# A change to a kernel

A Trainium2 kernel in Tile for eight cores. Each change is traced through the code before it is run; then its result is given, and at the end why.

## The inputs

From the reference program:

~~~python
D_MODEL = 2048
BATCH = 1
SEQ = 1024
DEPTH = 1
MIX_WIDTH = D_MODEL
LRU_WIDTH = MIX_WIDTH // 2
LRU_BLOCKS = 8
LRU_BLOCK_DIM = LRU_WIDTH // LRU_BLOCKS
CONV_WIDTH = 4
LRU_C = 8.0
ATT_WIDTH = MIX_WIDTH - LRU_WIDTH
ATT_HEADS = 8
HEAD_DIM = ATT_WIDTH // ATT_HEADS
KV_LATENT = 256
IDX_HEADS = 16
IDX_DIM = 64
INDEX_TOPK = 256
Q_BLOCK = 128
REL_BUCKETS = 32
REL_MAX_DIST = 128
EPS = 1e-6
IN_SIZES = (
    LRU_WIDTH,
    LRU_WIDTH,
    ATT_HEADS * HEAD_DIM,
    KV_LATENT,
    ATT_WIDTH,
    IDX_HEADS * IDX_DIM,
    IDX_DIM,
    IDX_HEADS,
)
IN_COLS = sum(IN_SIZES)
IN_SPLITS = tuple(int(v) for v in np.cumsum(IN_SIZES)[:-1])
kernel_name = "hymba_rglru_dsa_hybrid"
_drawn_inputs = setup_float32
def setup_float32(seed: int = 0) -> dict:
    key = jax.random.key(0)
    ks = jax.random.split(key, 20)
    f32 = jnp.float32
    nrm = lambda k, shape, scale: jax.random.normal(k, shape, f32) * scale
    a0 = jax.random.uniform(ks[9], (DEPTH, LRU_WIDTH), f32, 0.9, 0.999)
    s0 = a0 ** (1.0 / LRU_C)
    lam = jnp.log(s0) - jnp.log1p(-s0)
    return {
        "x": nrm(ks[0], (BATCH, SEQ, D_MODEL), 1.0),
        "norm_g": 1.0 + nrm(ks[1], (DEPTH, D_MODEL), 0.02),
        "w_in": nrm(ks[2], (DEPTH, D_MODEL, IN_COLS), D_MODEL ** -0.5),
        "conv_w": nrm(ks[3], (DEPTH, CONV_WIDTH, LRU_WIDTH), CONV_WIDTH ** -0.5),
        "conv_b": nrm(ks[4], (DEPTH, LRU_WIDTH), 0.01),
        "lru_wa": nrm(ks[5], (DEPTH, LRU_BLOCKS, LRU_BLOCK_DIM, LRU_BLOCK_DIM), LRU_BLOCK_DIM ** -0.5),
        "lru_ba": nrm(ks[6], (DEPTH, LRU_WIDTH), 0.01),
        "lru_wx": nrm(ks[7], (DEPTH, LRU_BLOCKS, LRU_BLOCK_DIM, LRU_BLOCK_DIM), LRU_BLOCK_DIM ** -0.5),
        "lru_bx": nrm(ks[8], (DEPTH, LRU_WIDTH), 0.01),
        "lru_lambda": lam,
        "ckv_norm_g": 1.0 + nrm(ks[10], (DEPTH, KV_LATENT), 0.02),
        "idx_k_norm_g": 1.0 + nrm(ks[11], (DEPTH, IDX_DIM), 0.02),
        "idx_k_norm_b": nrm(ks[12], (DEPTH, IDX_DIM), 0.01),
        "w_uk": nrm(ks[13], (DEPTH, ATT_HEADS, HEAD_DIM, KV_LATENT), HEAD_DIM ** -0.5),
        "w_uv": nrm(ks[14], (DEPTH, ATT_HEADS, KV_LATENT, HEAD_DIM), KV_LATENT ** -0.5),
        "w_out": nrm(ks[15], (DEPTH, MIX_WIDTH, D_MODEL), MIX_WIDTH ** -0.5),
        "rel_bias": nrm(ks[16], (REL_BUCKETS, ATT_HEADS), 0.5),
        "final_norm_g": 1.0 + nrm(ks[17], (D_MODEL,), 0.02),
    }
def setup_float32(seed=0):
    import zlib
    import numpy as np
    out = dict(_drawn_inputs(seed))
    spreads = {}
    factors = {'norm_g': 4.841,
     'conv_b': 10.77,
     'lru_ba': 64.0,
     'lru_bx': 64.0,
     'ckv_norm_g': 8.0,
     'idx_k_norm_g': 8.0,
     'idx_k_norm_b': 8.0,
     'final_norm_g': 8.002}
    for name, (base, spread) in spreads.items():
        noise = np.random.default_rng([zlib.crc32(name.encode()), seed]).standard_normal(out[name].shape)
        drawn = base * np.exp(spread * noise) if base else spread * noise
        out[name] = __import__('jax').numpy.asarray(drawn.astype(out[name].dtype))
    for name, factor in factors.items():
        out[name] = (out[name] * factor).astype(out[name].dtype)
    return out
def setup_inputs():
    return {k: jnp.asarray(v).astype(jnp.bfloat16) for k, v in setup_float32(0).items()}
~~~

## The kernel

This version passes the check below.

~~~python
import math
from contextlib import ExitStack
import ml_dtypes
import numpy as np
import concourse.bass as bass
from concourse.replica_groups import get_cc_xor_peer_info
from concourse import mybir
F32 = mybir.dt.float32
BF = mybir.dt.bfloat16
H16 = mybir.dt.float16
A = mybir.AluOpType
ACT = mybir.ActivationFunctionType
NEG = -1.0e30
EPS = 1e-6
S, D, K16 = 1024, 2048, 16
TOPK = 256
PLAN = ((1, 1), (2, 0), (2, 0), (2, 1), (1, 1), (2, 1))
NS2 = 4
NS4 = 6
SHARD = ("core_a", "core_b", "hbm")
def input_shard_spec():
    return {
        "conv_w": (None, None, SHARD),
        "conv_b": (None, SHARD),
        "lru_wa": (None, SHARD, None, None),
        "lru_ba": (None, SHARD),
        "lru_wx": (None, SHARD, None, None),
        "lru_bx": (None, SHARD),
        "lru_lambda": (None, SHARD),
    }
def _t5_bucket(dist):
    n = np.maximum(dist, 0)
    nf = np.maximum(n, 1).astype(np.float32)
    large = 16 + (np.log(nf / np.float32(16)) / np.float32(math.log(8.0)) * np.float32(16)).astype(np.int32)
    return np.where(n < 16, n, np.minimum(large, 31))
def _tables():
    bf = ml_dtypes.bfloat16
    i = np.arange(128)
    tbl = np.zeros((15, 128, 128), np.float32)
    for dlt in range(15):
        dd = dlt - 7
        tbl[dlt] = np.where(8 * (127 - i[None, :]) + dd <= 8 * i[:, None], 0.0, NEG)
    m = np.arange(256)
    oh = np.zeros((32, 15, 256), np.float32)
    for dlt in range(15):
        b = _t5_bucket(8 * (m - 127) - (dlt - 7))
        oh[b, dlt, m] = 1.0
    st = np.zeros((8, 128, 16), np.float32)
    for j in range(8):
        n = (8 * i + j + 1).astype(np.float64)
        st[j, :, 0] = 1.0 / n
        st[j, :, 1] = -np.sqrt(np.maximum(TOPK - 1, 0) / np.maximum(n - TOPK + 1, 1)) - 1e-3
        st[j, :, 2] = np.sqrt(np.maximum(n - TOPK, 0) / TOPK) + 1e-3
        st[j, :, 3] = np.where(n <= TOPK, -1.0e29, 0.0)
    st[:, :, 4:7] = (st[:, :, 2:3] - st[:, :, 1:2]) / 3
    st[:, :, 8:11] = np.arange(1, 4)
    st[:, :, 12:16] = 1024.5 - 2 * TOPK
    st[:, :, 12] = 1024.5 - TOPK
    return tbl.astype(bf), oh.reshape(32, 15 * 256).astype(bf), st
def kernel(tc, ins, outs, dbg=None):
    nc = tc.nc
    pid = nc.partition_id()
    G = [list(range(8))]
    x, w_in = ins["x"][0], ins["w_in"][0]
    out = outs[0][0]
    tbl_np, oh_np, st_np = _tables()
    tbl_d = nc.inline_tensor(tbl_np, name="c_tbl")
    oh_d = nc.inline_tensor(oh_np, name="c_oh")
    st_d = nc.inline_tensor(st_np, name="c_st")
    id_d = nc.inline_tensor(np.eye(128, dtype=np.float32), name="c_id")
    fl_d = nc.inline_tensor(np.ascontiguousarray(np.eye(128, dtype=np.float32)[::-1]), name="c_fl")
    v_d = nc.dram_tensor("v_bias", [8, 8, 256], BF)
    def dump(name, ap):
        if dbg is not None and name in dbg:
            nc.sync.dma_start(out=dbg[name][:, :], in_=ap)
    with ExitStack() as es:
        P = es.enter_context(tc.tile_pool(name="sb", bufs=1))
        PS = es.enter_context(tc.psum_pool(name="ps", bufs=1))
        def t(shape, dt, name, tag=None, bufs=1):
            return P.tile(shape, dt, name=name, tag=tag or name, bufs=bufs)
        def big(name):
            return PS.tile([128, 1024], F32, name=name, tag="big", bufs=2)
        def small(name, shape=(128, 512), dt=F32):
            return PS.tile(list(shape), dt, name=name, tag="small", bufs=4)
        V, AC, PO, TE = nc.vector, nc.scalar, nc.gpsimd, nc.tensor
        xT = t([128, K16, S], BF, "xT", tag="bigA")
        wv = w_in.rearrange("(k p) c -> p k c", p=128)
        x_own = t([128, D], BF, "x_own")
        idf = t([128, 128], F32, "idf")
        flf = t([128, 128], F32, "flf")
        flh = t([128, 128], H16, "flh")
        flb = t([128, 128], BF, "flb")
        g16 = t([16, 128], BF, "g16")
        rows8 = t([8, 128], BF, "rows8")
        cb = t([128, 8, 128], BF, "cb")
        st = t([128, 16], F32, "st")
        oh = t([32, 2048], BF, "oh", tag="acc")
        relb = t([32, 8], BF, "relb")
        gck = t([128, 256], BF, "gck")
        gik = t([128, 2, 64], BF, "gik")
        bik = t([128, 2, 64], BF, "bik")
        wax = t([128, 2, 128], BF, "wax")
        w_uk = t([128, 8, 256], BF, "w_uk")
        w_uv = t([128, 8, 2, 128], BF, "w_uv")
        k_src = t([128, 256], BF, "k_src")
        k_all = t([128, 8, 256], BF, "k_all")
        rr_src = t([128, 128], F32, "rr_src")
        rr_il = t([128, 8, 128], F32, "rr_all")
        qi_src = t([128, 8, 2, 128], BF, "qi_src", tag="qix", bufs=2)
        qi_all = t([128, 8, 2, 128], BF, "qi_all", tag="qix", bufs=2)
        c_src = t([128, 512], H16, "c_src")
        c_all = t([128, 8, 512], H16, "c_all")
        q_src = t([128, 8, 128], H16, "q_src", tag="s2", bufs=NS2)
        q_all = t([128, 8, 128], H16, "q_all")
        gb_src = t([128, 8, 128], H16, "gb_src", tag="s2", bufs=NS2)
        gb_all = t([128, 8, 128], H16, "gb_all")
        ya_src = t([128, 8, 128], H16, "ya_src", tag="s2", bufs=NS2)
        ya_all = t([128, 8, 128], H16, "ya_all")
        idh = t([128, 128], H16, "idh")
        idb = t([128, 128], BF, "idb")
        ones = t([128, 128], F32, "ones")
        nhalf = t([128, 2], F32, "nhalf")
        phalf = t([128, 1], F32, "phalf")
        gT = t([128, 16], F32, "gT")
        lru_s = t([128, 8], F32, "lru_s")
        hba = t([128, 2], F32, "hba")
        sp4 = t([128, 1], F32, "sp4")
        nsp4 = t([128, 1], F32, "nsp4")
        Wlo = t([128, K16, 208], BF, "Wlo", tag="Wlo")
        junk = t([128, D], BF, "junk", tag="o4")
        wA = [t([128, 4, 464], BF, f"wA{c}", tag="s4w", bufs=16) for c in range(4)]
        W16 = [t([128, 4, 464], H16, f"W16_{c}", tag="s4w", bufs=16) for c in range(4)]
        wB = [t([128, K16, 128], BF, f"wB{n}", tag="s4w", bufs=16) for n in range(4)]
        xg = xT[:].bitcast(H16)
        SY = nc.sync
        E = mybir.EngineType
        with tc.manual_schedule(engines={E.PE, E.DVE, E.Activation, E.Pool, E.SP}):
            PO.dma_start(out=g16[:], in_=ins["norm_g"][0].rearrange("(k p) -> k p", p=128))
            PO.dma_start(out=idf[:], in_=id_d[:, :])
            PO.dma_start(out=flf[:], in_=fl_d[:, :])
            PO.dma_start(out=rows8[0:4, :], in_=ins["conv_w"][0])
            PO.dma_start(out=rows8[4:5, :], in_=ins["conv_b"][:, :])
            PO.dma_start(out=rows8[5:6, :], in_=ins["lru_ba"][:, :])
            PO.dma_start(out=rows8[6:7, :], in_=ins["lru_bx"][:, :])
            PO.dma_start(out=rows8[7:8, :], in_=ins["lru_lambda"][:, :])
            def load_xT(k):
                SY.dma_start_transpose(out=xT[:, k, :], in_=x[:, k * 128:(k + 1) * 128])
            for c in range(4):
                ks = slice(4 * c, 4 * c + 4)
                SY.dma_start(out=wA[c][:, :, 0:128], in_=wv[:, ks, bass.ds(pid * 128 + 4352, 128)])
                load_xT(4 * c)
                SY.dma_start(out=wA[c][:, :, 128:208], in_=wv[:, ks, 5376:5456])
                SY.dma_start(out=wA[c][:, :, 208:464], in_=wv[:, ks, 3072:3328])
                for k in range(4 * c + 1, 4 * c + 4):
                    if k == 14:
                        SY.dma_start(out=x_own[:], in_=x.rearrange("(i j) d -> i j d", j=8)[:, bass.ds(pid, 1), :].rearrange("i j d -> i (j d)"))
                    load_xT(k)
            SY.dma_start(out=gck[:], in_=ins["ckv_norm_g"][0].partition_broadcast(128))
            for a in range(2):
                SY.dma_start(out=gik[:, a, :], in_=ins["idx_k_norm_g"][0].partition_broadcast(128))
                SY.dma_start(out=bik[:, a, :], in_=ins["idx_k_norm_b"][0].partition_broadcast(128))
            PO.dma_start(out=st[:], in_=st_d[bass.ds(pid, 1), :, :].rearrange("j q c -> q (j c)"))
            PO.dma_start(out=relb[:], in_=ins["rel_bias"][:, :])
            wcol = lambda n: wv[:, :, bass.ds(pid * 128 + (2048, 0, 1024, 3328)[n], 128)]
            for k in range(0, K16, 8):
                SY.dma_start(out=wB[1][:, k:k + 8, :], in_=wcol(1)[:, k:k + 8, :])
            SY.dma_start(out=cb[:], in_=tbl_d[bass.ds(7 - pid, 8), :, :].rearrange("r q i -> q r i"))
            SY.dma_start(out=oh[:], in_=oh_d[:, bass.ds((7 - pid) * 256, 2048)])
            SY.dma_start(out=wB[2][:], in_=wcol(2))
            V.memset(ones[:], 1.0)
            V.memset(nhalf[:], -0.5)
            V.memset(phalf[:], 0.5)
            V.tensor_copy(idb[:], idf[:])
            pg = small("pg", (128, 16), BF)
            TE.transpose(pg[:], g16[:], idb[0:16, 0:16])
            V.tensor_copy(gT[:], pg[:])
            V.tensor_copy(idh[:], idf[:])
            V.tensor_copy(flh[:], flf[:])
            V.tensor_copy(flb[:], flf[:])
            p_qi = big("p_qi")
            p_sh = small("p_sh")
            def scale_x(k):
                V.tensor_scalar(xg[:, k, :], xT[:, k, :], gT[:, k:k + 1], None, A.mult)
            for k in range(K16):
                w = wA[k // 4]
                wk, w16, wl = w[:, k % 4, :], W16[k // 4][:, k % 4, :], Wlo[:, k, :]
                V.tensor_scalar(w16, wk, gT[:, k:k + 1], None, A.mult)
                V.scalar_tensor_tensor(wl, wk[:, 0:208], gT[:, k:k + 1], w16[:, 0:208], A.mult, A.subtract)
                if k >= 3:
                    scale_x(k - 3)
                if k == 6:
                    pr8 = small("pr8", (128, 8), BF)
                    TE.transpose(pr8[:], rows8[:], idb[0:8, 0:8])
                    V.tensor_copy(lru_s[:], pr8[:])
                    V.tensor_scalar(hba[:], lru_s[:, 5:7], 0.5, None, A.mult)
                    AC.activation(sp4[:], lru_s[:, 7:8], ACT.Softplus, scale=-1.0)
                    V.tensor_scalar(sp4[:], sp4[:], 4.0, None, A.mult)
                    V.tensor_scalar(nsp4[:], sp4[:], -1.0, None, A.mult)
                own = xT[:, k, bass.ds(pid, 128, step=8)]
                TE.matmul(p_sh[:, 0:336], lhsT=own, rhs=w16[:, 128:464], start=(k == 0), stop=False)
                TE.matmul(p_sh[:, 0:80], lhsT=own, rhs=wl[:, 128:208], start=False, stop=(k == K16 - 1))
                for h in range(2):
                    ts = slice(512 * h, 512 * h + 512)
                    TE.matmul(p_qi[:, ts], lhsT=w16[:, 0:128], rhs=xT[:, k, ts], start=(k == 0), stop=False)
                for h in range(2):
                    ts = slice(512 * h, 512 * h + 512)
                    TE.matmul(p_qi[:, ts], lhsT=wl[:, 0:128], rhs=xT[:, k, ts], start=False, stop=(k == K16 - 1))
            recv = (k_all, qi_all, c_all, q_all, gb_all, ya_all, rr_il)
            for d in recv:
                PO.tensor_copy(d[:].rearrange("p r f -> p (r f)")[:, 0:16] if len(d.shape) == 3 else d[:, 0, 0, 0:16], xT[:, :, 0])
            cc_cm = tc.collective(replica_groups=G, shared_outs=[d[:] for d in recv], sems=7)
            cc = cc_cm.__enter__()
            def proj_part(n, ps, k0, k1):
                for k in range(k0, k1):
                    for h in range(2):
                        TE.matmul(ps[:, 512 * h:512 * h + 512], lhsT=wB[n][:, k, :], rhs=xg[:, k, 512 * h:512 * h + 512],
                                  start=(k == 0), stop=(k == K16 - 1))
            ssx = t([128, 2], F32, "ssx")
            emsx = t([128, 1], F32, "emsx")
            pw = t([128, 2], F32, "pw")
            dg = t([128, 128], F32, "dg")
            bst = t([128, 6], F32, "bst")
            bag = t([128, 2], F32, "bag")
            kr = t([128, 2], F32, "kr")
            kn = t([128, 2, 64], F32, "kn")
            knb = t([128, 2, 128], BF, "knb")
            cst = t([128, 2], F32, "cst")
            V.scalar_tensor_tensor(junk[:, 1024:2048], x_own[:, 1024:2048], 1.0, x_own[:, 1024:2048], A.mult, A.mult, accum_out=ssx[:, 1:2])
            AC.activation(junk[:, 0:1024], x_own[:, 0:1024], ACT.Square, accum_out=ssx[:, 0:1])
            qiv = [p_qi[:, 512 * h:512 * h + 512].rearrange("p (i s) -> p s i", s=8) for h in range(2)]
            AC.copy(qi_src[:, :, 0, 0:64], qiv[0])
            AC.copy(qi_src[:, :, 0, 64:128], qiv[1])
            V.tensor_scalar(ssx[:, 0:1], ssx[:, 0:1], ssx[:, 1:2], 1.0 / D, A.add, A.mult)
            V.tensor_scalar(emsx[:], ssx[:, 0:1], EPS, EPS, A.add, A.mult)
            V.bn_stats(bst[:], p_sh[:, 0:64])
            V.bn_aggr(bag[:], bst[:])
            V.tensor_scalar(kr[:, 0:1], bag[:, 1:2], emsx[:], None, A.add)
            PO.tensor_tensor(kr[:, 1:2], kr[:, 0:1], nhalf[:, 0:1], A.pow)
            V.tensor_scalar(pw[:, 0:1], ssx[:, 0:1], EPS, None, A.add)
            V.tensor_tensor(qi_src[:, :, 1, 0:64], qiv[0], qi_src[:, :, 0, 0:64], A.subtract)
            p_xa = big("p_xa")
            proj_part(1, p_xa, 0, 4)
            for a in range(2):
                V.tensor_scalar(kn[:, a, :], p_sh[:, 0:64], bag[:, 0:1], kr[:, 1:2], A.subtract, A.mult)
            AC.activation(junk[:, 0:256], p_sh[:, 80:336], ACT.Square, accum_out=cst[:, 0:1])
            V.tensor_tensor(kn[:], kn[:], gik[:], A.mult)
            V.tensor_tensor(kn[:], kn[:], bik[:], A.add)
            knf = kn[:].rearrange("p a b -> p (a b)")
            V.tensor_copy(knb[:, 0, :], knf)
            V.tensor_tensor(knb[:, 1, :], knf, knb[:, 0, :], A.subtract)
            p_kT = small("p_kT", (128, 256))
            for a in range(2):
                TE.matmul(p_kT[:, 128 * a:128 * a + 128], lhsT=knb[:, a, :], rhs=flb[:], start=True, stop=True)
            V.tensor_tensor(qi_src[:, :, 1, 64:128], qiv[1], qi_src[:, :, 0, 64:128], A.subtract)
            V.tensor_copy(k_src[:], p_kT[:])
            inc = cc.remote_dma_broadcast_einops(k_all[:], k_src[:], remote_sem=cc.sems[0], repeat="R p f -> S p R f")
            cc.wait_inc(cc.sems[0], inc, acquire=[k_all[:]])
            inc = cc.remote_dma_broadcast_einops(
                qi_all[:].rearrange("p r a b -> p r (a b)"), qi_src[:].rearrange("p r a b -> p r (a b)"),
                remote_sem=cc.sems[1], rearrange="R p S f -> S p R f")
            cc.wait_inc(cc.sems[1], inc, acquire=[qi_all[:]])
            V.tensor_scalar(pw[:, 1:2], cst[:, 0:1], 1.0 / 256, emsx[:], A.mult, A.add)
            PO.tensor_tensor(pw[:], pw[:], nhalf[:], A.pow)
            for k in range(13, 16):
                scale_x(k)
            V.tensor_scalar(dg[:], idf[:], pw[:, 0:1], None, A.mult)
            p_rr = small("p_rr", (128, 128))
            proj_part(1, p_xa, 4, 13)
            TE.matmul(p_rr[:], lhsT=ones[:], rhs=dg[:], start=True, stop=True)
            V.tensor_copy(rr_src[:], p_rr[:])
            inc = cc.remote_dma_broadcast_einops(rr_il[:], rr_src[:], remote_sem=cc.sems[6], repeat="R p f -> S p R f")
            cc.wait_inc(cc.sems[6], inc, acquire=[rr_il[:]])
            cn = junk[:, 1024:1280].bitcast(H16)
            V.scalar_tensor_tensor(cn, p_sh[:, 80:336], pw[:, 1:2], gck[:], A.mult, A.mult)
            vb = t([8, 2048], BF, "vb", tag="Wlo")
            for n in range(4):
                pv = small(f"pv{n}", (8, 512))
                TE.matmul(pv[:], lhsT=relb[:], rhs=oh[:, 512 * n:512 * n + 512], start=True, stop=True)
                AC.copy(vb[:, 512 * n:512 * n + 512], pv[:])
            proj_part(1, p_xa, 13, K16)
            wab = t([128, 16], F32, "wab")
            wsg = t([128, 16], F32, "wsg")
            AC.activation(wab[:], p_sh[:, 64:80], ACT.Abs)
            AC.activation(wsg[:], p_sh[:, 64:80], ACT.Sign)
            p_cT = small("p_cT", (128, 4, 128))
            TE.matmul(p_cT[:, 0:2, :], lhsT=flh[:], rhs=cn, start=True, stop=True)
            for ct in range(2):
                TE.matmul(p_cT[:, 2 + ct, :], lhsT=cn[:, ct * 128:ct * 128 + 128], rhs=flh[:], start=True, stop=True)
            V.tensor_copy(c_src[:], p_cT[:].rearrange("p a b -> p (a b)"))
            inc = cc.remote_dma_broadcast_einops(c_all[:], c_src[:], remote_sem=cc.sems[2], repeat="R p f -> S p R f")
            cc.wait_inc(cc.sems[2], inc, acquire=[c_all[:]])
            gates = [wB[0][:, 0, 0:1], wB[3][:, 0, 0:1], w_uk[:, 0, 0:1], wax[:, 0, 0:1], w_uv[:, 0, 0, 0:1]]
            for g in gates:
                PO.tensor_copy(g, qi_all[:, 7, 0, 0:1])
            SY.dma_start(out=w_uk[:], in_=ins["w_uk"][0].rearrange("h d c -> d h c"))
            SY.dma_start(out=wax[:, 0, :], in_=ins["lru_wa"][0, 0])
            SY.dma_start(out=wax[:, 1, :], in_=ins["lru_wx"][0, 0])
            SY.dma_start(out=wB[0][:], in_=wcol(0))
            SY.dma_start(out=wB[3][:], in_=wcol(3))
            SY.dma_start(out=w_uv[:], in_=ins["w_uv"][0].rearrange("h (t c) d -> c h t d", c=128))
            SY.dma_start(out=v_d[:, :, :].rearrange("h a m -> h (a m)"), in_=vb[:])
            LW = lambda name: t([128, 1024], F32, name, tag="s4w", bufs=16)
            ctmp, xc, av, om = LW("ctmp"), LW("xc"), LW("av"), LW("om")
            th = [LW("th0"), LW("th1")]
            bh = [t([128, 2, 8, 128], BF, f"bh{h}", tag="s4w", bufs=16) for h in range(4)]
            for h in range(8):
                bhd = SY.dma_start(out=bh[h // 2][:, h % 2, :, :], in_=bass.AP(v_d, h * 2048, [[1, 128], [256, 8], [1, 128]]))
            xa = t([128, 1027], F32, "xa", tag="xa")
            V.memset(xa[:, 0:3], 0.0)
            V.tensor_tensor(xa[:, 3:1027].rearrange("p (i r) -> p r i", r=8), p_xa[:].rearrange("p (i r) -> p r i", r=8), rr_il[:], A.mult)
        NR = 8
        acc = t([128, 1024], F32, "acc", tag="acc")
        xch = t([128, 1024], H16, "xch", tag="s2", bufs=NS2)
        LR = lambda name: t([128, 1024], F32, name, tag="s4", bufs=NS4)
        gfin = t([128, D], BF, "gfin", tag="Wlo")
        w_out, last = [], [bhd, bhd]
        def load_w_out(n):
            for k in range(len(w_out), len(w_out) + n):
                w = t([128, D], BF, f"wo{k}", tag="s4w", bufs=16)
                d = SY.dma_start(out=w[:], in_=ins["w_out"][0][128 * k:128 * k + 128, :])
                if len(last) >= 2:
                    tc.add_manual_dep(d.ins, last[-2].ins.name, mybir.DependencyInfo(mybir.DependencyClass.Sync, mybir.DependencyReason.DATA), reason="two loads in flight")
                last.append(d)
                w_out.append(w)
        L2 = lambda name: t([128, 1024], H16, name, tag="s2", bufs=NS2)
        flat = lambda a: a[:].rearrange("p a b -> p (a b)")
        p_ga = big("p_ga")
        ga, tha, gb, thb = L2("ga"), L2("tha"), L2("gb"), L2("thb")
        with tc.manual_schedule(engines={E.PE, E.DVE, E.Activation, E.Pool, E.SP}):
            def gate(n, h):
                pgt = small(f"p_gate{n}{h}")
                TE.matmul(pgt[:], lhsT=wax[:, n, :], rhs=xch[:, 512 * h:512 * h + 512], start=True, stop=True)
                AC.activation(th[n][:, 512 * h:512 * h + 512], pgt[:], ACT.Tanh, bias=hba[:, n:n + 1], scale=0.5)
            io8 = t([128, 8], F32, "io8")
            for n in range(8):
                PO.memset(io8[:, n:n + 1], float(n + 1))
            PO.tensor_scalar(ctmp[:], xa[:, 0:1024], lru_s[:, 0:1], lru_s[:, 4:5], A.mult, A.add)
            V.tensor_scalar(xc[:], xa[:, 1:1025], lru_s[:, 1:2], None, A.mult)
            for n in range(2, 4):
                V.scalar_tensor_tensor(xc[:], xa[:, n:n + 1024], lru_s[:, n:n + 1], xc[:], A.mult, A.add)
            PO.tensor_tensor(xc[:], xc[:], ctmp[:], A.add)
            def f_gates():
                for n in range(2):
                    gate(n, 0)
                    gate(n, 1)
                PO.tensor_scalar(th[1][:], th[1][:], 1.0, 1.0, A.add, A.mult)
                PO.tensor_tensor(th[1][:], th[1][:], xc[:], A.mult)
            def f_av():
                AC.activation(av[:], th[0][:], ACT.Exp, bias=nsp4[:], scale=nsp4[:])
                PO.tensor_tensor(om[:], av[:], av[:], A.mult)
            def f_decay():
                AC.activation(th[0][:], th[0][:], ACT.Tanh, bias=sp4[:], scale=sp4[:])
                PO.tensor_scalar(om[:], om[:], 1.0, 1.0, A.add, A.mult)
                PO.tensor_tensor(om[:], om[:], th[0][:], A.mult)
            fill = {
                2: lambda: V.tensor_copy(xch[:], xc[:]),
                3: f_gates,
                4: f_av,
                5: f_decay,
            }
            gsteps = [round(16 * n / 13) for n in range(14)]
            for s in range(8):
                R2 = [LR(f"R{2 * s + e}") for e in range(2)]
                for half in range(2):
                    rs = slice(4 * half, 4 * half + 4)
                    cs = slice(512 * half, 512 * half + 512)
                    pab = [small(f"sc{s}_{half}_{e}") for e in range(2)]
                    for n, (a, b) in enumerate(((0, 0), (1, 0), (0, 1))):
                        for e in range(2):
                            pr = slice(64 * e, 64 * e + 64)
                            TE.matmul(pab[e][:], lhsT=qi_all[pr, s, a, :], rhs=k_all[pr, rs, 128 * b:128 * b + 128],
                                      start=(n == 0), stop=(n == 2))
                    for e in range(2):
                        AC.activation(R2[e][:, cs], pab[e][:], ACT.Relu, scale=wab[:, 2 * s + e:2 * s + e + 1])
                    if 0 < 2 * s + half < 14:
                        proj_part(2, p_ga, gsteps[2 * s + half - 1], gsteps[2 * s + half])
                if s in fill:
                    fill[s]()
                for e in range(2):
                    hh = 2 * s + e
                    prev = flat(cb) if hh == 0 else acc[:]
                    V.scalar_tensor_tensor(acc[:], R2[e][:], wsg[:, hh:hh + 1], prev, A.mult, A.add)
                    if hh == 0:
                        cm = t([128, 1024], BF, "cm", tag="s2", bufs=NS2)
                        V.tensor_scalar(cm[:], flat(cb), -1.0, None, A.is_ge)
                    if hh == 12:
                        V.tensor_tensor(ga[:].rearrange("p (i r) -> p r i", r=8), p_ga[:].rearrange("p (i r) -> p r i", r=8), rr_il[:], A.mult)
            AC.activation(tha[:], ga[:], ACT.Tanh, scale=0.5)
            AC.activation(om[:], om[:], ACT.Sqrt)
            PO.tensor_scalar(tha[:], tha[:], 1.0, 0.25, A.add, A.mult)
            ksum = t([128, 2], F32, "ksum")
            M = LR("M")
            V.scalar_tensor_tensor(M[:], acc[:], 1.0, cm[:], A.mult, A.mult, accum_out=ksum[:, 0:1])
            V.scalar_tensor_tensor(M[:], M[:], 1.0, M[:], A.mult, A.mult, accum_out=ksum[:, 1:2])
            sc = t([128, 36], F32, "sc")
            mu, mm, sg, lo, hi, hib, wr, c1, nn = (sc[:, n:n + 1] for n in range(9))
            T4, c4, ind4, w0, w1, base = (sc[:, n:n + 3] for n in range(12, 36, 4))
            PO.tensor_scalar(mu, ksum[:, 0:1], st[:, 0:1], 1.0, A.mult, A.mult)
            PO.tensor_scalar(mm, mu, mu, 1 - 1e-4, A.mult, A.mult)
            PO.tensor_scalar(wr, mu, -1.0, mu, A.mult, A.max)
            PO.tensor_scalar(mu, wr, -2e-3, mu, A.mult, A.add)
            PO.tensor_scalar(wr, wr, 4e-3 / 3, 1.0, A.mult, A.mult)
            V.scalar_tensor_tensor(sg, ksum[:, 1:2], st[:, 0:1], mm, A.mult, A.subtract)
            PO.tensor_tensor(sg, sg, phalf[:], A.pow)
            V.scalar_tensor_tensor(lo, sg, st[:, 1:2], mu, A.mult, A.add)
            V.tensor_scalar(w0, st[:, 4:7], sg, wr, A.mult, A.add)
            V.tensor_scalar(T4[:, 0:2], st[:, 8:10], w0[:, 0:1], lo, A.mult, A.add)
            Sl = LR("Sl")
            PO.memset(om[:, 0:1], 1.0)
            PO.tensor_tensor(th[1][:], th[1][:], om[:], A.mult)
            PO.tensor_tensor(tha[:], tha[:], ga[:], A.mult)
            qabs = t([128, 8, 2, 128], H16, "qabs")
            PQ = {}
            def mm_qabs(n):
                pq = PQ[n] = small(f"pq{n}", (128, 4, 128))
                for e in range(2):
                    for ct in range(2):
                        TE.matmul(pq[:, 2 * e + ct, :], lhsT=w_uk[:, 2 * n + e, ct * 128:ct * 128 + 128], rhs=q_all[:, 2 * n + e, :], start=True, stop=True)
            def cp_qabs(n):
                AC.activation(qabs[:, 2 * n:2 * n + 2, :, :].rearrange("p h a b -> p (h a b)"), PQ[n][:].rearrange("p a b -> p (a b)"), ACT.Copy, scale=128 ** -0.5)
            def out_mm(half, src, c4):
                po = small(f"pout{half}{c4}")
                for k in range(8):
                    TE.matmul(po[:], lhsT=src[:, k, :], rhs=w_out[8 * half + k][:, 512 * c4:512 * c4 + 512], start=(k == 0), stop=(k == 7))
                return po
            def xres(c4):
                return xres2[c4 // 2][:, 512 * (c4 % 2):512 * (c4 % 2) + 512]
            def out_ya(c4):
                AC.copy(xres(c4), pouts[c4][:])
                add_x(c4)
            def add_x(c4):
                PO.tensor_tensor(xres(c4), xres(c4), x_own[:, 512 * c4:512 * c4 + 512], A.add)
            p_q = big("p_q")
            proj_part(0, p_q, 0, K16)
            p_gb = big("p_gb")
            proj_part(3, p_gb, 0, K16)
            def rec(n):
                if n == 2:
                    V.tensor_tensor_scan(th[1][:], av[:], th[1][:], 0.0, A.mult, A.add)
                elif n == 3:
                    V.tensor_tensor(ya_src[:].rearrange("p s i -> p i s"), tha[:].rearrange("p (i s) -> p i s", s=8),
                                    th[1][:].rearrange("p (i s) -> p i s", s=8), A.mult)
                    inc = cc.remote_dma_broadcast_einops(ya_all[:], ya_src[:], remote_sem=cc.sems[5], rearrange="R p S f -> S p R f")
                    cc.wait_inc(cc.sems[5], inc, acquire=[ya_all[:]])
                elif n == 1:
                    V.tensor_tensor(q_src[:], p_q[:].rearrange("p (i r) -> p r i", r=8), rr_il[:], A.mult)
                    inc = cc.remote_dma_broadcast_einops(q_all[:], q_src[:], remote_sem=cc.sems[3], rearrange="R p S f -> S p R f")
                    cc.wait_inc(cc.sems[3], inc, acquire=[q_all[:]])
                    V.tensor_scalar(Sl[:], acc[:], lo, None, A.subtract)
                elif n == 5:
                    V.tensor_tensor(gb[:].rearrange("p (r i) -> p r i", r=8), p_gb[:].rearrange("p (i r) -> p r i", r=8), rr_il[:], A.mult)
            load_w_out(K16)
            SY.dma_start(out=gfin[:], in_=ins["final_norm_g"][:].partition_broadcast(128))
            xres2 = [LR(f"xres{n}") for n in range(2)]
            PL = {}
            def e_bias(h):
                pl = PL[h] = big(f"pl{h}")
                for half in range(2):
                    TE.matmul(pl[:, 512 * half:512 * half + 512], lhsT=idb[:], rhs=bh[0][:, h, 4 * half:4 * half + 4, :], start=True, stop=False)
            def e_pl(h):
                pl = PL[h] if h < 2 else big(f"pl{h}")
                PL[h] = pl
                for half in range(2):
                    for ct in range(2):
                        TE.matmul(pl[:, 512 * half:512 * half + 512], lhsT=qabs[:, h, ct, :],
                                  rhs=c_all[:, 4 * half:4 * half + 4, 256 + 128 * ct:384 + 128 * ct], start=(ct == 0 and h > 1), stop=(ct == 1))
            for rd, (na, nv) in enumerate(PLAN):
                for n in range(na):
                    AC.activation(junk[:, 1024 * n:1024 * n + 1024], acc[:], ACT.Sign, bias=T4[:, n + 1:n + 2], scale=-1.0, accum_out=c4[:, n + 1:n + 2])
                if nv:
                    V.tensor_scalar(cm[:], acc[:], T4[:, 0:1], 0.0, A.is_lt, A.add, accum_out=c4[:, 0:1])
                if rd:
                    V.tensor_scalar(lo, nn, w1[:, 0:1], lo, A.mult, A.add)
                last_rd = rd == len(PLAN) - 1
                if last_rd:
                    V.tensor_tensor(hib, lo, w0[:, 0:1], A.add)
                else:
                    na1, nv1 = PLAN[rd + 1]
                    m = na1 + nv1
                    V.tensor_scalar(w1, w0, 1.0 / (1 + m), None, A.mult)
                    V.tensor_scalar(base[:, 0:m], st[:, 8:8 + m], w1[:, 0:1], lo, A.mult, A.add)
                rec(rd)
                V.scalar_tensor_tensor(ind4[:, 1 - nv:1 + na], c4[:, 1 - nv:1 + na], 0.0, st[:, 13 - nv:13 + na], A.add, A.is_le, accum_out=nn)
                if last_rd:
                    V.tensor_scalar(hi, nn, w0[:, 0:1], hib, A.mult, A.add)
                else:
                    V.scalar_tensor_tensor(T4[:, 1 - nv1:1 + na1], w0[:, 0:m], nn, base[:, 0:m], A.mult, A.add)
                    w0, w1 = w1, w0
                if rd == 3:
                    pouts = [out_mm(0, ya_all, c4) for c4 in range(2)]
                if rd == 2:
                    e_bias(0)
                    mm_qabs(0)
                    cp_qabs(0)
                    e_pl(0)
                if rd == 5:
                    out_ya(0)
                    e_bias(1)
                    e_pl(1)
                    mm_qabs(1)
                    pouts.append(out_mm(0, ya_all, 2))
            AC.activation(junk[:, 0:1024], acc[:], ACT.Sign, bias=hi, scale=-1.0, accum_out=c1)
            PO.tensor_scalar(c1, c1, 0.5, float(TOPK - 512), A.mult, A.add)
            PO.tensor_scalar(c1, c1, 1.0, 8.0, A.max, A.min)
            AC.activation(thb[:], gb[:], ACT.Tanh, scale=0.5)
            PO.tensor_scalar(thb[:], thb[:], 1.0, 1.0, A.add, A.mult)
            PO.tensor_tensor(flat(gb_src), thb[:], gb[:], A.mult)
            AC.copy(xres(1), pouts[1][:])
            cp_qabs(1)
            mm_qabs(2)
            inc = cc.remote_dma_broadcast_einops(gb_all[:], gb_src[:], remote_sem=cc.sems[4], rearrange="R p S f -> S p R f")
            cc.wait_inc(cc.sems[4], inc, acquire=[gb_all[:]])
            V.scalar_tensor_tensor(M[:], acc[:], hi, Sl[:], A.is_lt, A.mult)
            m8 = t([128, 8], F32, "m8")
            V.max(m8[:], M[:])
            V.tensor_scalar(m8[:], m8[:], 0.0, st[:, 3:4], A.max, A.add)
            oneh = t([128, 8], F32, "oneh")
            th_ = t([128, 1], F32, "theta")
            V.scalar_tensor_tensor(oneh[:], io8[:], c1, m8[:], A.is_equal, A.mult, accum_out=th_[:])
            mb = t([128, 1024], BF, "mb")
            V.tensor_scalar(mb[:], Sl[:], th_[:], NEG, A.is_lt, A.mult)
            dump("acc", acc[:]); dump("mb", mb[:])
            LMs = t([128, 2, 1024], F32, "LMs", tag="bigA")
            yb = t([128, 8, 128], H16, "yb", tag="q_all")
            PR, Z, DZ, PP, PT, OT, MX, PY = {}, {}, {}, {}, {}, {}, {}, {}
            def bm(h):
                return bh[h // 2][:, h % 2, :, :].rearrange("p r i -> p (r i)")
            def e_bm(h, eng):
                eng.tensor_tensor(bm(h), bm(h), mb[:], A.add)
            def e_ttr(h):
                MX[h] = t([128, 1], F32, f"mx{h}", tag="mx", bufs=4)
                V.tensor_tensor_reduce(LMs[:, h % 2, :], PL[h][:], bm(h) if h > 1 else mb[:], -1.0, 3.0e38, A.add, A.min, MX[h][:])
            def e_exp(h):
                PR[h] = t([128, 8, 128], H16, f"pr{h}", tag="s2", bufs=NS2)
                Z[h] = t([128, 1], F32, f"z{h}", tag="z", bufs=4)
                AC.activation(flat(PR[h]), LMs[:, h % 2, :], ACT.Exp, bias=MX[h][:], scale=-1.0, accum_out=Z[h][:])
            def e_norm(h):
                DZ[h] = t([128, 128], H16, f"dz{h}", tag="dz", bufs=2)
                V.reciprocal(Z[h][:], Z[h][:])
                V.tensor_scalar(DZ[h][:], idh[:], Z[h][:], None, A.mult)
            def e_pp(h):
                PT[h] = t([128, 8, 128], H16, f"pT{h}", tag="qix", bufs=2)
                for half in range(2):
                    pp = small(f"pp{h}{half}")
                    for r in range(4):
                        TE.matmul(pp[:, 128 * r:128 * r + 128], lhsT=PR[h][:, 4 * half + r, :], rhs=DZ[h][:], start=True, stop=True)
                    PP[h, half] = pp
            def e_pT(h, copy, half):
                copy(PT[h][:, 4 * half:4 * half + 4, :].rearrange("p a b -> p (a b)"), PP[h, half][:])
            def e_po(h):
                po = small(f"po{h}", (128, 2, 128))
                for ct in range(2):
                    for r in range(8):
                        TE.matmul(po[:, ct, :], lhsT=c_all[:, r, ct * 128:ct * 128 + 128], rhs=PT[h][:, r, :], start=(r == 0), stop=(r == 7))
                OT[h] = t([128, 2, 128], H16, f"oT{h}", tag="oT", bufs=2)
                AC.copy(OT[h][:], po[:])
            def e_py(h):
                if h < 7:
                    PY[0] = small(f"py{h}", (128, 2, 128))
                py = PY[0][:, h // 7, :]
                for ct in range(2):
                    TE.matmul(py, lhsT=w_uv[:, h, ct, :], rhs=OT[h][:, ct, :], start=(ct == 0), stop=(ct == 1))
                V.scalar_tensor_tensor(yb[:, h, :], py, 0.5, gb_all[:, h, :], A.mult, A.mult)
            e_ttr(0)
            e_exp(0)
            AC.copy(xres(2), pouts[2][:])
            cp_qabs(2)
            e_pl(2)
            mm_qabs(3)
            e_ttr(1)
            e_bm(2, V)
            for h in range(3, 8):
                e_bm(h, PO)
            for c4 in range(1, 3):
                add_x(c4)
            e_norm(0)
            for i in range(8):
                if 0 < i < 6:
                    e_pl(i + 2)
                e_pp(i)
                if i + 1 < 8:
                    e_exp(i + 1)
                if i + 2 < 8:
                    e_ttr(i + 2)
                e_pT(i, AC.copy, 0)
                e_pT(i, V.tensor_copy, 1)
                if i + 1 < 8:
                    e_norm(i + 1)
                if i == 0:
                    cp_qabs(3)
                if i > 0:
                    e_po(i - 1)
                if i == 7:
                    p_out = {n: big(f"p_out{n}") for n in (2, 3)}
                    for k in range(8):
                        TE.matmul(p_out[3][:, 0:512], lhsT=ya_all[:, k, :], rhs=w_out[k][:, 1536:2048], start=(k == 0), stop=False)
                if i > 1:
                    e_py(i - 2)
            p_out.update({n: small(f"p_out{n}") for n in range(2)})
            def out_yb(c4, k):
                TE.matmul(p_out[c4][:, 0:512], lhsT=yb[:, k, :],
                          rhs=w_out[8 + k][:, 512 * c4:512 * c4 + 512], start=(k == 0 and c4 < 3), stop=(k == 7))
            for c4 in range(4):
                out_yb(c4, 0)
            e_po(7)
            e_py(6)
            for k in range(1, 6):
                for c4 in range(4):
                    out_yb(c4, k)
                if k == 3:
                    e_py(7)
            dump("ya", flat(ya_all)); dump("yb", flat(yb))
            fs = t([128, 4], F32, "fs")
            fr = t([128, 1], F32, "fr")
            o_src = t([128, 4, 512], BF, "o_src", tag="acc")
            def times_g(c4, eng):
                xr = xres2[c4 // 2][:, 512 * (c4 % 2):512 * (c4 % 2) + 512]
                eng.tensor_tensor(xr, xr, gfin[:, 512 * c4:512 * c4 + 512], A.mult)
            for c4 in range(4):
                for k in range(6, 8):
                    out_yb(c4, k)
                V.tensor_tensor(xres(c4), p_out[c4][:, 0:512], xres(c4) if c4 < 3 else x_own[:, 1536:2048], A.add)
                AC.activation(junk[:, 512 * c4:512 * c4 + 512], xres2[c4 // 2][:, 512 * (c4 % 2):512 * (c4 % 2) + 512], ACT.Square, accum_out=fs[:, c4:c4 + 1])
                if c4 < 2:
                    times_g(c4, PO)
            times_g(2, V)
            V.tensor_reduce(fr[:], fs[:], mybir.AxisListType.X, A.add)
            V.tensor_scalar(fr[:], fr[:], 1.0 / D, EPS, A.mult, A.add)
            times_g(3, V)
            PO.tensor_tensor(fr[:], fr[:], nhalf[:, 0:1], A.pow)
            cc_cm.__exit__(None, None, None)
            o_big = t([128, 4, 8, 512], BF, "o_big", tag="bigA")
            ov = out.rearrange("(i r) c -> i r c", r=8)
            with tc.collective(replica_groups=G, shared_outs=[o_big[:]], sems=4) as oc:
                for c4 in range(4):
                    if c4 % 2:
                        AC.activation(o_src[:, c4, :], xres(c4), ACT.Copy, scale=fr[:])
                    else:
                        V.tensor_scalar(o_src[:, c4, :], xres(c4), fr[:], None, A.mult)
                for arm in tc.SwitchCoreId([E.Pool, E.SP, E.Activation], n=128):
                    rank = arm.logical % 8
                    if rank:
                        peer = get_cc_xor_peer_info(arm.logical, rank, node_id_4=arm.node_id_4)
                        for c4 in range(4):
                            oc.remote_dma(o_big[:, c4, rank, :], o_src[:, c4, :], remote_sem=oc.sems[c4], pid=peer.peer_pid,
                                          routing_id=peer.peer_routing_id, dma_engine_mask=peer.peer_dma_mask)
                        continue
                    oc.wait_entry_barrier(synchronizes=[])
                    n = sum(bin(get_cc_xor_peer_info(arm.logical ^ r, r, node_id_4=arm.node_id_4).peer_dma_mask).count("1") for r in range(1, 8))
                    for c4 in range(4):
                        oc.wait_inc(oc.sems[c4], n, acquire=[o_big[:, c4]])
                    for c4 in range(4):
                        cs = slice(512 * c4, 512 * c4 + 512)
                        AC.dma_start(out=ov[:, 0, cs], in_=o_src[:, c4, :])
                        SY.dma_start(out=ov[:, 1:8, cs], in_=o_big[:, c4, 1:8, :])
~~~

## The check

Each version is built for the chip and then run in the instruction-level simulator with its race detector on. The run must end, and the outputs must be finite and agree with the reference within bounds. A version can fail by a data race, a semaphore race, a deadlock, NaN or inf, wrong values, a read of memory that it has not written, or a refusal by the build. The simulator fills memory that was never written with NaN and refuses most reads of bytes that still belong to an earlier tile. Tile gives a tile its slot at its first write; tiles of one tag take their slots in the order in which the code first writes them, while other ready work may be reordered; a deadlock over slots is found when the kernel is built.

## Change 1, to the kernel above

~~~diff
--- before.py
+++ after.py
@@ -563,16 +563,11 @@
                 V.scalar_tensor_tensor(yb[:, h, :], py, 0.5, gb_all[:, h, :], A.mult, A.mult)
             e_ttr(0)
             e_exp(0)
-            AC.copy(xres(2), pouts[2][:])
-            cp_qabs(2)
             e_pl(2)
-            mm_qabs(3)
             e_ttr(1)
             e_bm(2, V)
             for h in range(3, 8):
                 e_bm(h, PO)
-            for c4 in range(1, 3):
-                add_x(c4)
             e_norm(0)
             for i in range(8):
                 if 0 < i < 6:
@@ -580,13 +575,21 @@
                 e_pp(i)
                 if i + 1 < 8:
                     e_exp(i + 1)
-                if i + 2 < 8:
+                if i == 0:
+                    cp_qabs(2)
+                    AC.copy(xres(2), pouts[2][:])
+                    add_x(1)
+                    add_x(2)
+                if i + 2 < 8 and i != 5:
                     e_ttr(i + 2)
                 e_pT(i, AC.copy, 0)
                 e_pT(i, V.tensor_copy, 1)
                 if i + 1 < 8:
                     e_norm(i + 1)
-                if i == 0:
+                if i == 5:
+                    e_ttr(i + 2)
+                if i == 1:
+                    mm_qabs(3)
                     cp_qabs(3)
                 if i > 0:
                     e_po(i - 1)
~~~

### Trace

1. The hunks in order.
 - Hunk 1a removes `AC.copy(xres(2), pouts[2][:])` and `cp_qabs(2)` from between `e_exp(0)` and `e_pl(2)`: ScalarE reads of two `small` PSUM tiles, with writes of `xres2[1]` (tag `s4`) and `qabs` heads 4, 5.
 - Hunk 1b removes `mm_qabs(3)` after `e_pl(2)`: TensorE, one `small` tile `pq3`.
 - Hunk 1c removes the Pool calls `add_x(1)` and `add_x(2)` before `e_norm(0)`.
 - Hunk 2a puts `cp_qabs(2)`, the `xres(2)` copy, `add_x(1)` and `add_x(2)` in trip 0 after `e_exp(1)`.
 - Hunk 2b keeps `e_ttr(7)` out of its old place at i=5 and issues it after `e_norm(6)`.
 - Hunk 2c moves the qabs(3) work from trip 0 to trip 1: `mm_qabs(3)` then `cp_qabs(3)`, before `e_po(0)`. No semaphore, shape or pool size is altered.

2. Does `e_pl(2)` read `qabs` bytes not yet written? It takes `lhsT=qabs[:, h, ct, :]` with h=2. `cp_qabs(n)` writes `qabs[:, 2 * n:2 * n + 2, ...]`, so heads 2 and 3 come from `cp_qabs(1)`, which stands after the rounds and before `mm_qabs(2)`. It is unmoved and precedes `e_pl(2)` in the text.

3. Later heads: `e_pl(i + 2)` runs for i=1..5, that is h=3..7. Head 3 at i=1 has `cp_qabs(1)`. Head 4 at i=2 and head 5 at i=3 have `cp_qabs(2)` in trip 0. Head 6 at i=4 and head 7 at i=5 have `cp_qabs(3)` in trip 1. Every writer is traced before its reader, so Tile records a read-after-write dependency and emits the wait.

4. Does `cp_qabs(3)` find `PQ[3]`? `mm_qabs(3)` sets it on the line directly above, under the same `if i == 1:`. `PQ[2]` was set by `mm_qabs(2)` before the gb broadcast, and `pouts[2]` was appended at rd=5. Both exist at trip 0.

5. The PSUM `small` tag has 4 slots, and two tiles now stay live longer. First writes in code order near the change: pout00, pout01, pq1, pout02, pq2, pp00, pp01, pp10, pp11, pq3, po0, pp20, pp21, po1, py0. At rd=5 the line order is `mm_qabs(1)` and then `out_mm(0, ya_all, 2)`, so pq1 precedes pout02.
 On entry to trip 0, pout02 and pq2 are live. pout00 was read by `out_ya(0)`, pout01 by `AC.copy(xres(1), pouts[1][:])`, and pq1 by `cp_qabs(1)`. `e_pp(0)` needs two slots, so four are full: exactly the limit, not over it.

6. Can the full tag deadlock at trip 1? `e_pp(1)` needs two slots on TensorE. Their releases are ScalarE's `cp_qabs(2)` and the `xres(2)` copy, or the two `e_pT(0, ...)` copies; all are in trip 0. ScalarE there runs `e_exp(1)`, `cp_qabs(2)`, the copy, then `e_pT(0, AC.copy, 0)`.
 - `e_exp(1)` waits for `e_ttr(1)`, which waits for PL[1] (written at rd=5) and `mb`.
 - `cp_qabs(2)` waits for `mm_qabs(2)`, earlier on TensorE than `e_pl(2)`.
 - The pT copy waits for `e_pp(0)`, which needs DZ[0] from `e_norm(0)`, placed before the loop.
 None of these waits on anything TensorE issues in trip 1, so no cycle exists.

7. Then pq3. With pp10 and pp11 live, the slots of the trip 0 tiles are free or about to be. Four places back lies pp00, read by trip 0's ScalarE copy. Four places back from po0 lies pp01, read by VectorE in trip 0. `cp_qabs(3)` on ScalarE waits for `mm_qabs(3)`. TensorE reaches that after `e_pp(1)`, whose inputs PR[1] and DZ[1] are produced in trip 0 by `e_exp(1)` and `e_norm(1)`. ScalarE has nothing in front of `cp_qabs(3)` that needs a later TensorE instruction: `e_exp(2)` needs `e_ttr(2)`, and `e_pT(1, AC.copy, 0)` needs `e_pp(1)`.

8. Trip 2: pp20, pp21, po1, py0 follow pp10, pp11, pq3, po0 four back. Releases: the trip 1 pT copies, `cp_qabs(3)`, and the `OT[0]` copy inside `e_po(0)`. All lie in trip 1. Trip 3 repeats with period four: pp30 behind pp20, po2 behind po1, py1 behind py0, whose reader is the VectorE multiply in trip 2. The order is settled from there.

9. The `big` tag has 2 slots. pl2 takes PL[0]'s slot, released by `e_ttr(0)`, which stands before it. pl3 at i=1 needs PL[1], released by `e_ttr(1)` before the loop. pl7 at i=5 needs the slot of PL[5], read by `e_ttr(5)` at i=3. Within this tag, moving `e_ttr(7)` delays only PL[7]'s release. Its next user is one of `p_out` 2 and 3, first written at i=7, after VectorE has passed trip 5. No wait points backwards.

10. `e_ttr(7)` itself: it writes `LMs[:, 1, :]` and MX[7] and reads PL[7] and `bm(7)`. The former reader of LMs half 1 is `e_exp(5)` at i=4, which precedes it; `e_exp(6)` at i=5 uses half 0. `e_exp(7)` is at i=6 and reads both new values after the moved line. What now stands ahead of it on VectorE? `e_pT(5, V.tensor_copy, 1)` needs `e_pp(5)`, and `e_norm(6)` needs Z[6] from `e_exp(6)`, itself fed by `e_ttr(6)` of trip 4. Neither needs head 7. Is head 7 skipped or doubled? At i=5 the guard `i != 5` drops the first call and `if i == 5` supplies one; heads 2..6 keep the old line.

11. Is `mx` (4 slots) or `z` (4 slots) upset? MX keeps its head order, 6 before 7. MX[7] needs MX[3], last read by `e_exp(3)` at i=2. Z order is untouched, because `e_exp` calls are in the same order. PR in `s2` and PT in `qix` also keep their order.

12. `xres2[1]` gets its slot at the moved `xres(2)` copy. Tag `s4` holds 6, and the last first-writers are M, Sl, xres0, xres1; after the score loop its R tiles have no further readers. No `s4` tile follows xres1, so a later first write starves nobody.

13. The Pool adds: `add_x(1)` reads `xres(1)`, copied by ScalarE before the gb broadcast; `add_x(2)` reads the half copied on the line above. Each core handles its own partitions elementwise, and Tile supplies the cross-engine wait on ScalarE. Both finish before the final `V.tensor_tensor(xres(c4), p_out[c4]..., xres(c4) ...)` by tracked dependency. `xres(3)` is written only there, from `x_own`, as before. `Pool` touches no PSUM here: both operands are SBUF.

14. PSUM collisions and accumulation: the Trainium skill's PSUM page warns that two engines on one bank and quadrant raise an error, and that a `first_mm` clears its bank's bits. Each `small` tile fits one 2 KiB bank, pq3 included (4 × 128 fp32). Its groups open and close one after another on disjoint columns, and no other group is open in that tile. Slot reuse orders the engines by the releases in steps 5 to 8.

15. Does removing the Python loop over `c4` leave a name unset? The functions take `c4` as a parameter, and the tail rebinds it with `for c4 in range(4)`. The score slices named `c4` are last used in the rounds.

16. Weighing: no printed line gives a missing writer, an unordered pair or a backward wait. The riskiest new access is `e_pp(0)` filling the fourth `small` slot while pout02 and pq2 are still held; it closes because `cp_qabs(2)` and `AC.copy(xres(2), pouts[2][:])` stand ahead of `e_pp(1)` and depend on nothing after it. The arithmetic is the same operations in another order. The forecast is that the version passes.

Verdict before the run: it passes the check (chance of passing: 95 in 100).

### Result

The version passed the check.

## Why change 1 passed

A near version read memory that it had not written, or went out of bounds:

~~~text
concourse.bass_interp.WorkerFailure: Worker process crashed during simulation: 1 (exit code 1), 2 (exit code 1), 3 (exit code 1), 4 (exit code 1), 5 (exit code 1), 6 (exit code 1), 7 (exit code 1), 8 (exit code 1)
Worker 1 raised RuntimeError: Attempt to read data for sbuf tensor xres1_919 (id: 133) accessed memory that's potentially conflicting with
- R13_744 (line 80, id: 108)
(The other workers' errors are in this exception's `raised`, and on stderr.)
~~~

From that version to this one:

~~~diff
--- before.py
+++ after.py
@@ -569,6 +569,4 @@
             for h in range(3, 8):
                 e_bm(h, PO)
-            for c4 in range(1, 3):
-                add_x(c4)
             e_norm(0)
             for i in range(8):
@@ -581,4 +579,6 @@
                     cp_qabs(2)
                     AC.copy(xres(2), pouts[2][:])
+                    add_x(1)
+                    add_x(2)
                 if i + 2 < 8 and i != 5:
                     e_ttr(i + 2)
~~~

The easiest place to break was the second half of `xres2`, tile `xres1`, once its first write moved into trip 0. `AC.copy(xres(2), pouts[2][:])` is that first write, and `add_x(2)` reads the same half in place. The kernel stays right because the change puts `add_x(1)` and `add_x(2)` below the copy inside `if i == 0:`. Tile then records `add_x(2)` as a read after the copy.

In the near version the copy had already moved into trip 0, but `for c4 in range(1, 3): add_x(c4)` still stood before the loop. `add_x(2)` was thus the first instruction to touch `xres1`, and it read the slot before anything had filled it.

The message fits. Tag `s4` has 6 slots and is first written in the order R0 to R15, M, Sl, xres0, xres1. `xres1` is number 19 counted from 0, and 19 − 6 = 13, so its slot last held `R13`, the tile that the message names.

The rule comes from the printed check: a slot is given at a tile's first write, and most reads of bytes that still belong to an earlier tile are refused. Semaphores do not enter into it.

On a chip. No chip run of this version is shown, and a pass in the simulator leaves that open.

The trace in hindsight. The forecast was right. Step 13 decides it: `add_x(2)` "reads the half copied on the line above" (strictly two lines above, with `add_x(1)` between). Step 12 rightly places the slot of `xres2[1]` at the moved copy.

Step 13 is false in one point: "`xres(3)` is written only there". `times_g(3, V)` also writes that half in place later; the verdict is unaffected.

Step 9 is also false in one point: only `p_out[3]` is first written at i=7. `p_out[2]`, which in first-write order takes the slot of PL[7], is first written after the loop by `out_yb(2, 0)`, so the conclusion stands. Step 1 is loose on hunk 2c: only `cp_qabs(3)` came from trip 0, while `mm_qabs(3)` stood before the loop, as hunk 1b says.

Step 16 ranks the fourth `small` slot as the riskiest access, while the near version broke at `add_x(2)`. Recounted in first-write order, pp10 lies four places behind pout02, pp11 behind pq2, pq3 behind pp00 and po0 behind pp01. The pass settles the deadlock doubts of steps 5 to 9 for the build. No step rested on left-out lines.

To carry over. When the copy that first fills a tile is moved later, check that every in-place read-and-write of that tile has moved below it; otherwise the reader takes the slot with the earlier tile's bytes still in it.
